# A change to a kernel

A Trainium2 kernel in raw Bass. Each change is traced through the code before it is run; then its result is given, and at the end why.

## The inputs

From the reference program:

~~~python
D_MODEL = 1024
BATCH = 1
SEQ = 256
DEPTH = 1
CHUNK = 64
Q_BLOCK = 128
SB_HEAD_DIM = 64
SB_HEADS = D_MODEL // 128
SB_WIDTH = SB_HEADS * SB_HEAD_DIM
SSM_WIDTH = D_MODEL // 2
SSM_GROUP = 16
SSM_GROUPS = SSM_WIDTH // SSM_GROUP
SSM_STATE = 64
N_MEM = 256
XA_HEADS = 4
XA_HEAD_DIM = D_MODEL // XA_HEADS
D_FF = 11 * D_MODEL // 4
CONV_WIDTH = 3
RMS_EPS = 1e-6
IN_WIDTH = 3 * SB_WIDTH + SSM_WIDTH + 2 * D_MODEL
D_MIX = D_MODEL
D_MLSTM = D_MIX // 2
N_MLSTM_HEADS = 4
DH_MLSTM = D_MLSTM // N_MLSTM_HEADS
CONV_W = 4
D_GMLP = D_MIX - D_MLSTM
N_GMLP_GROUPS = 8
DG_GMLP = D_GMLP // N_GMLP_GROUPS
GMLP_BLOCK = 128
D_IN = 4 * D_MLSTM + 2 * N_MLSTM_HEADS + 2 * D_GMLP
N_EXPERT_GROUPS = 4
EXPERTS_PER_GROUP = 8
N_EXPERTS = N_EXPERT_GROUPS * EXPERTS_PER_GROUP
TOP_K = 2
D_FF_EXPERT = 512
MOE_BLOCK = 128
EPS = 1e-6
_drawn_inputs = setup_inputs
def setup_inputs(seed=0):
    out = dict(first_inputs(seed))
    for name, value in second_inputs(seed + 1).items():
        if name != "x":
            out[name + "_2"] = value
    return out
def setup_inputs(seed=0):
    import zlib
    import numpy as np
    out = dict(_drawn_inputs(seed))
    spreads = {}
    factors = {'b_gate': 7.304,
     'ssm_a_re': 8.0,
     'ssm_b_re': 3.189,
     'ssm_b_im': 3.04,
     'ssm_c_re': 2.862,
     'ssm_c_im': 2.847,
     'ssm_b_glu': 6.614,
     'ffn_conv_b': 4.994,
     'norm1_g_2': 3.528,
     'b_igate_2': 8.0,
     'g_mlstm_out_2': 4.148,
     'g_gmlp_v_2': 8.0,
     'b_spatial_2': 8.0,
     'g_gmlp_out_2': 6.251,
     'norm2_g_2': 4.044,
     'b_router_group_2': 8.0,
     'b_router_expert_2': 4.932,
     'final_g_2': 2.917}
    for name, (base, spread) in spreads.items():
        noise = np.random.default_rng([zlib.crc32(name.encode()), seed]).standard_normal(out[name].shape)
        drawn = base * np.exp(spread * noise) if base else spread * noise
        out[name] = __import__('jax').numpy.asarray(drawn.astype(out[name].dtype))
    for name, factor in factors.items():
        out[name] = (out[name] * factor).astype(out[name].dtype)
    return out
~~~

## The kernel

This version passes the check below. Parts that the changes do not touch are left out, as marked.

~~~python
from contextlib import ExitStack
import numpy as np
import concourse.bass as bass
from concourse import mybir
ALU = mybir.AluOpType
ACT = mybir.ActivationFunctionType
F32 = mybir.dt.float32
I32 = mybir.dt.int32
F32R = mybir.dt.float32r
AX = mybir.AxisListType
P = 128
D = 1024
T = 256
KT = D // P
TT = T // P
RING = 6
SPLIT_RING = 4
UNIT = 8 * P
EPS = 1e-6
# ... lines 20 to 26 left out
NE = 32
EG = 8
NG = 4
CAP = 64
MAXR = T // CAP
PAIRS = NE // 2
FE = 512
# ... lines 34 to 71 left out
def high_freed(m):
    if m < EARLY_SPLITS:
        return m - SPLIT_RING if m >= SPLIT_RING else None
# ... lines 75 to 93 stand in the diff
        self.at = {key: n for n, (key, _) in enumerate(plan)}
    def bank(self, key):
        return self.banks[self.at[key] % len(self.banks)]
    def claim(self, pe, key):
        before = self.at[key] - len(self.banks)
        if before >= 0:
            pe.wait_ge(*self.read(self.plan[before][0]))
    def read(self, key):
        reader = self.plan[self.at[key]][1]
        semaphore, start, step = self.freed[reader]
        return semaphore, start + step * sum(r == reader for _, r in self.plan[:self.at[key] + 1])
def program(nc, dram, out):
    with ExitStack() as ctx:
        def sb(name, shape, dt=F32):
            return ctx.enter_context(nc.sbuf_tensor(name, shape, dt))
        def sem(name):
            return ctx.enter_context(nc.semaphore(name))
# ... lines 111 to 117 left out
        sq = sb("sq", [P, KT, T])
        ident = sb("ident", [P, P])
        ones = sb("ones", [P, P])
        tri = sb("tri", [P, P])
        before = sb("before", [P, P])
# ... lines 123 to 127 left out
        cols = sb("cols", [P, NCOLS])
        hb = sb("hb", [P, 24])
        ms = sb("ms", [P, 24])
        ri = sb("ri", [P, 24], I32)
        rstd = sb("rstd", [P, 24])
# ... lines 133 to 136 left out
        bbd = sb("bbd", [P, 2, 4, P])
        def view(start, *shape, parts=P):
            n = int(np.prod(shape))
            v = arena[0:parts, start:start + n]
            if len(shape) == 1:
                return v
            names = "abcd"[:len(shape)]
            sizes = {names[i]: shape[i] for i in range(len(shape))}
            return v.rearrange(f"p ({' '.join(names)}) -> p {' '.join(names)}", **sizes)
# ... lines 146 to 162 left out
        zm, az, sp, w1 = view(25600, 384), view(25984, 384), view(26368, 384), view(26752, 384)
# ... lines 164 to 168 left out
        mem = view(28160, KT, T)
# ... lines 170 to 201 left out
        gm = view(19456, 4, T)
# ... lines 203 to 209 stand in the diff
        rsm = view(2480, TT, 16)
# ... lines 211 to 215 left out
        first = view(2680, EG)
        selw = view(2688, TT, NE)
        selm = view(2752, TT, NE)
        rank = view(2816, TT, MAXR * NE + 4)
        wall = view(3080, TT, MAXR * NE + 4)
        gat = view(3344, TT, 2 * CAP)
        scw = view(3600, TT, 2 * CAP)
        scwT = rounded("scatter_turned", 3856, [P, T])
        xg = view(4112, KT, 2 * CAP)
        gate_th = view(5136, FE)
        act_ = view(5648, FE)
# ... lines 227 to 235 stand in the diff
            return ring[:, n:n + 2].rearrange("p a n -> p (a n)")
        held = [view(24576 + 2 * UNIT * n, 2 * UNIT) for n in range(3)]
        held += [view(16384 + 2 * UNIT * n, 2 * UNIT) for n in range(4)]
# ... lines 239 to 245 stand in the diff
        landed = [sem(f"landed{i}") for i in range(RING)]
        expert_in = [sem(f"expert_in{i}") for i in range(HELD)]
        expert_used = sem("expert_used")
# ... lines 249 to 251 left out
        s_par2, s_par3 = sem("mixer2_params_in"), sem("router_params_in")
        s_out = sem("out_stored")
# ... lines 254 to 256 left out
        squares, sums, scales, spread = sem("squares_ready"), sem("sums_ready"), sem("scales_ready"), sem("spread_ready")
        scaled, rb_ready = sem("post_scaled"), sem("spread_copied")
        h_ready, x_ready = sem("h_ready"), sem("x_ready")
        act_chain, dve_chain, pool_chain = sem("act_chain"), sem("dve_chain"), sem("pool_chain")
        p_freed = {"act": sem("pbank_freed_act"), "dve": sem("pbank_freed_dve")}
        x_freed = {"act": sem("xbank_freed_act"), "dve": sem("xbank_freed_dve")}
# ... lines 263 to 276 left out
        if_done, if_ready, if_ln, if_rows, em_ready = (sem("if_done"), sem("if_ready"), sem("if_ln"),
# ... lines 278 to 283 left out
        xg_high_in, xg_low_in = sem("gained_high"), sem("gained_low")
# ... lines 285 to 300 stand in the diff
        pplan += [(("gate", i), "act") for i in range(8)] + [(("glu", i), "act") for i in range(2)]
# ... lines 302 to 308 left out
        pplan += [(("ug", i), "act") for i in range(2)] + [(("o2", 0), "act")]
# ... lines 310 to 315 stand in the diff
                xplan += [(("bu", 2 * r), "dve"), (("z", r), "dve")]
# ... lines 317 to 330 left out
        xplan += [(("s2", 0), "dve"), (("s2", 1), "dve"), (("hspread", 0), "op32"), (("hspread", 1), "op32")]
        xplan += [(("num", 0), "dve"), (("num", 1), "dve"), (("rows", 2), "decay"), (("rows", 3), "decay")]
# ... lines 333 to 339 stand in the diff
            start = COLS[name][0] + i
            return cols[:, start:start + 1]
        block = ctx.enter_context(nc.Block())
        @block.sync
        def _(sp):
            for half in range(2):
                some = slice(half * KT // 2, (half + 1) * KT // 2)
                sp.dma_start(x[:, some], dram["xT"][:, some]).then_inc(s_x[half], 16)
            for n in range(RING):
                sp.dma_start(ring[:, n], dram["stream"][n]).then_inc(landed[n], 16)
            sp.wait_ge(bbd_zeroed, 1)
            for g in range(8):
                for c in range(2):
                    sp.dma_start(bbd[16 * g:16 * g + 16, c, :, (g % 2) * 64:(g % 2) * 64 + 64],
                                 dram["ssm_b"][16 * g:16 * g + 16, c]).then_inc(s_par, 16)
            sp.dma_start(craw[:], dram["ssm_c"]).then_inc(s_par, 16)
            stream = dram["stream"]
            with sp.Fori(1, DENSE // RING) as i:
                for s in range(RING):
                    sp.wait_ge(used, RING * i + (s + 1 - RING))
                    sp.dma_start(ring[:, s], stream[bass.ds(RING * i + s, 1)].rearrange("a p n -> p (a n)")
                                 ).then_inc(landed[s], 16)
            experts = dram["experts"]
            sp.wait_ge(op_low, KT)
            for s in range(3, 9):
# ... lines 365 to 392 stand in the diff
            n = [0]
            def link(ins):
                n[0] += 1
                ins.then_inc(pool_chain, 1)
                pool.wait_ge(pool_chain, n[0])
# ... lines 398 to 400 left out
            pool.dma_start(mem, dram["memT"]).then_inc(s_mem, 16)
            pool.memset(bbd[:], 0.0).then_inc(bbd_zeroed, 1)
# ... lines 403 to 425 left out
            pool.dma_start(mixw, dram["mixw"]).then_inc(s_par2, 16)
            for g in range(2):
                pool.dma_start(bsp[64 * g:64 * g + 64], bass.AP(
                    tensor=dram["bsp"].tensor, offset=g * P, ap=[[0, 64], [2 * P, 4], [1, P]])).then_inc(s_par2, 16)
            pool.dma_start(w_if, dram["w_if"]).then_inc(s_par2, 16)
            pool.dma_start(b_if, dram["b_if"]).then_inc(s_par2, 16)
            pool.dma_start(w_r, dram["w_r"]).then_inc(s_par3, 16)
            pool.dma_start(b_r, bass.AP(tensor=dram["b_r"].tensor, offset=0, ap=[[0, P], [1, 36]])
                           ).then_inc(s_par3, 16)
        @block.scalar
        def _(act):
            n = [0]
            def link(ins):
                n[0] += 1
                ins.then_inc(act_chain, 1)
                act.wait_ge(act_chain, n[0])
            def square_input(norm, src, ready=None, dst=sq):
                if norm:
                    act.wait_ge(sums, norm)
                for i in range(4):
                    if ready is not None:
                        act.wait_ge(x_ready, ready + i + 1)
                    act.activation(dst[:, 2 * i:2 * i + 2], src[:, 2 * i:2 * i + 2], ACT.Square).then_inc(squares, 1)
# ... lines 449 to 475 left out
            def two(v, i):
                return v[:, 2 * i:2 * i + 2].rearrange("p a t -> p (a t)")
# ... lines 478 to 587 left out
            for i in range(8 + 1):
                if i < 8:
# ... lines 590 to 592 left out
                    act.activation(prob[:, i % 2], xb.bank(("sc", i))[:, 0:T], ACT.Exp, bias=sm[:, 0, i:i + 1],
                                   accum_out=sm[:, 1, i:i + 1]).then_inc(x_freed["act"], 1)
# ... lines 595 to 702 left out
            act.copy(gT, xb.bank(("gT", 0))[:, 0:2 * TT * MH].rearrange("p (c a b) -> p c a b", c=2, a=TT)
                     ).then_inc(x_freed["act"], 1)
# ... lines 705 to 714 left out
            act.activation(sq[:, 4:8], gm, ACT.Square).then_inc(hsq, 1)
# ... lines 716 to 725 left out
            def head_squares(i):
                act.wait_ge(hm_ready, 2 * i + 2)
                act.activation(two(sq, i), two(hm, i), ACT.Square).then_inc(hsq, 1)
# ... lines 729 to 736 left out
            operand_high(yh[:, 2:4], h[:, 2:4], 2)
# ... lines 738 to 775 stand in the diff
            def link(ins):
                n[0] += 1
                ins.then_inc(dve_chain, 1)
                dve.wait_ge(dve_chain, n[0])
            def two(v, i):
                return v[:, 2 * i:2 * i + 2].rearrange("p a t -> p (a t)")
            def ts(o, a, s1, op0, s2=None, op1=None):
                if op1 is None:
                    return dve.tensor_scalar(o, a, s1, None, op0)
                return dve.tensor_scalar(o, a, s1, s2, op0, op1)
            def tt_(o, a, b, op):
                return dve.tensor_tensor(o, a, b, op)
            def stt(o, a, s1, b, op0, op1):
                return dve.scalar_tensor_tensor(out=o, in0=a, scalar=s1, in1=b, op0=op0, op1=op1)
            def rsqrt(w, at=0):
                a, y, t = ms[:, at:at + w], rstd[:, at:at + w], rt[:, at:at + w]
                link(ts(ri[:, at:at + w], a.bitcast(I32), 1, ALU.logical_shift_right))
                link(ts(y.bitcast(I32), ri[:, at:at + w], -1, ALU.mult, RSQRT_SEED, ALU.add))
                for step in range(3):
                    if w == TT:
                        for c in range(w):
                            ins = stt(t[:, c:c + 1], y[:, c:c + 1], a[:, c:c + 1], y[:, c:c + 1], ALU.mult, ALU.mult)
                        link(ins)
                    else:
                        link(tt_(t, a, y, ALU.mult))
                        link(tt_(t, t, y, ALU.mult))
                    ins = stt(y, t, 1.5, y, ALU.add, ALU.mult)
                    if step < 2:
                        link(ins)
                return ins
            def norm_scale(norm):
                dve.wait_ge(sums, norm + 1)
                link(ts(ms[:, 0:TT], STAT[:, 0:TT], -0.5 / D, ALU.mult, -0.5 * EPS, ALU.add))
                rsqrt(TT).then_inc(scales, 1)
            def normed(norm, src, dst, done):
                dve.wait_ge(spread, norm + 1)
                for k in range(KT):
                    stt(dst[:, k], src[:, k], col(NORMS[norm], k), STAT[:, T:2 * T], ALU.mult, ALU.mult
                        ).then_inc(done, 1)
# ... lines 815 to 1245 left out
            weights_low("out2", 7)
# ... lines 1247 to 1271 stand in the diff
            def pick(values, w, where, best, tmp):
# ... lines 1273 to 1282 left out
            ts(r_[0], r_[5], -1.0, ALU.mult).then_inc(rt_max, 1)
# ... lines 1284 to 1288 left out
            tt_(r_[3], r_[12], r_[7], ALU.subtract).then_inc(rt_max, 1)
# ... lines 1290 to 1305 left out
            dve.tensor_reduce(cnt[:, 0:1], bank[:, 2 * NE:3 * NE], AX.X, ALU.max).then_inc(x_freed["dve"], 1)
            dve.wait_ge(*xb.read(("rank", 0)))
            link(stt(lmask, selm, -1.0, lmask, ALU.add, ALU.add))
            def places(r):
                dve.tensor_copy(wall[:, :, NE * r:NE * r + NE], selw)
                link(ts(rank[:, :, NE * r:NE * r + NE], lmask, float(-CAP * r), ALU.add))
            def gather_matrix(first_column):
# ... lines 1313 to 1319 stand in the diff
            link(ts(cnt[:, 1:2], cnt[:, 0:1], CAP + 0.5, ALU.is_gt, 1.0, ALU.add))
            for r in range(2, MAXR):
                link(ts(cnt[:, 2:3], cnt[:, 0:1], CAP * r + 0.5, ALU.is_gt))
                link(tt_(cnt[:, 1:2], cnt[:, 1:2], cnt[:, 2:3], ALU.add))
# ... lines 1324 to 1365 stand in the diff
                k = UNIT_AT[key]
                pe.wait_ge(landed[k % RING], 16 * (k // RING + 1))
                return ring[:, k % RING]
            def mm(o, a, b, start, stop):
                return pe.matmul(o, a, b, start=start, stop=stop, skip_group_check=True)
# ... lines 1371 to 1379 left out
            def norm_sum(norm, i):
                src = msq if norm == 1 else sq
                pe.wait_ge(squares, 4 * norm + i + 1)
                for k in range(2 * i, 2 * i + 2):
                    for tt in range(TT):
                        ins = mm(STAT[:, tt:tt + 1], src[:, k, tt * P:tt * P + P], ones[:, 0:1],
                                 k == 0 and tt == 0, k == KT - 1)
                if i == 3:
                    ins.then_inc(sums, 1)
            def norm_sums(norm, first=0, beside=None):
                for i in range(first, 4):
                    norm_sum(norm, i)
                if beside is not None:
                    beside()
                norm_spread(norm)
            def norm_spread(norm):
                pe.wait_ge(scales, norm + 1)
# ... lines 1397 to 1689 left out
            pe.wait_ge(*xb.read(("gT", 0)))
# ... lines 1691 to 1722 left out
            def out_tiles(n_, tiles):
                w_high, w_low = split_unit(("out2", n_))
                o = pb.bank(("out2", n_ // 2))[:, (n_ % 2) * T:(n_ % 2) * T + T]
                for k in tiles:
                    pe.wait_ge(op_low, (k - 4 if k >= 4 else k + 4) + 1)
                    tile = slice(k * P, k * P + P)
# ... lines 1729 to 1734 stand in the diff
            head_values(2)
# ... lines 1736 to 1746 left out
            for i in range(2, 4):
                pb.claim(pe, ("out2", i))
# ... lines 1749 to 1776 stand in the diff
            mm(o[:, 0:NE], before[:], selm[:, 0], True, True)
            mm(o[:, NE:2 * NE], before[:], selm[:, 1], True, False)
# ... lines 1779 to 1850 stand in the diff
# ... lines 1851 to 1856 left out
def lay_out(a):
# ... lines 1858 to 1874 left out
    experts = np.empty((PAIRS, PER_PAIR, P, 2, UNIT), np.float32)
# ... lines 1876 to 1878 left out
    def column(v):
        return v.reshape(-1, P).T
# ... lines 1881 to 1887 stand in the diff
# ... lines 1888 to 1895 left out
    return {
# ... lines 1897 to 1906 left out
        "w_if": np.concatenate([win2[:, 2048:2052], np.zeros((D, 28), np.float32), win2[:, 2052:2056]], axis=1
                               ).reshape(KT, P, 36).transpose(1, 0, 2),
# ... lines 1909 to 1914 stand in the diff
# ... lines 1915 to 1917 left out
# ... lines 1918 to 1924 stand in the diff
~~~

## The check

Each version is built for the chip and then run in the instruction-level simulator with its race detector on. The run must end, and the outputs must be finite and agree with the reference within bounds. A version can fail by a data race, a semaphore race, a deadlock, NaN or inf, wrong values, a read of memory that it has not written, or a refusal by the build. The simulator fills memory that was never written with NaN and refuses most reads of bytes that still belong to an earlier tile.

## Change 1, to the kernel above

~~~diff
--- before.py
+++ after.py
@@ -75,19 +75,20 @@
     return max(m - LATE_RING, EARLY_SPLITS - 1)
 PER_PAIR = 12
 LOADS = PAIRS * PER_PAIR
-HELD = 16
+HELD = 19
 EARLY_LOADS = (6, 10, 14)
-BODY = 4
+IN_SLOT = [len(range(s, LOADS, HELD)) for s in range(HELD)]
 assert DENSE % RING == 0
-assert LOADS % HELD == 0 and BODY * PER_PAIR % HELD == 0 and PAIRS % BODY == 0
 COLS = {}
 for name, width in (("mix_pre", 8), ("mix_post", 8), ("xa_pre", 8), ("xa_post", 8), ("mem", 8), ("ffn_pre", 8),
-                    ("ffn_post", 8), ("norm1", 8), ("norm2", 8), ("final", 8), ("b_gate", 16), ("d", 4),
+                    ("ffn_post", 8), ("norm1", 8), ("norm2", 8), ("b_gate", 16), ("d", 4),
                     ("b_glu", 4), ("conv0", 44), ("conv1", 44), ("conv2", 44), ("conv_b", 44), ("qk0", 8),
                     ("qk1", 8), ("qk2", 8), ("qk3", 8), ("g_mlstm", 4), ("g_v", 4), ("g_gmlp", 4)):
     COLS[name] = sum(w for _, w in COLS.values()), width
 NCOLS = sum(w for _, w in COLS.values())
-NORMS = ["mix_pre", "mem", "mix_post", "xa_pre", "xa_post", "ffn_pre", "ffn_post", "norm1", "norm2", "final"]
+NORMS = ["mix_pre", "mem", "mix_post", "xa_pre", "xa_post", "ffn_pre", "ffn_post", "norm1", "norm2"]
+def total(r, per_round, n):
+    return n if r is None else r * per_round + n
 class BankRing:
     def __init__(self, banks, plan, freed):
         self.banks, self.plan, self.freed = banks, plan, freed
@@ -203,7 +204,7 @@
         bsp = view(20480, 4, P)
         ifr = view(20992, 10, T, parts=MH)
         w_if = bbd[:].rearrange("p a b c -> p (a b c)")[:, 0:KT * 36].rearrange("p (k c) -> p k c", k=KT)
-        xtok = view(0, TT, D)
+        xres = view(0, TT, D)
         w_r = view(30720, KT, 36)
         b_r = view(31008, 36)
         lg = view(2400, TT, 36)
@@ -227,9 +228,11 @@
         hx = view(6160, FE)
         hT = view(6672, FE // P, 2 * CAP)
         ygh, ygl = rounded("yg_high_part", 12288, [P, D]), rounded("yg_low_part", 13312, [P, D])
+        scrap = view(5136, 4, 512)
         cnt = view(7696, 4)
-        zero = view(7184, 512)
         w_slot = view(7700, 1)
+        tsum = view(7704, 2, TT)
+        final_row = bbd[:].rearrange("p a b c -> p (a b c)")
         def parts_double(n):
             return parts[:, n * UNIT:(n + 2) * UNIT]
         def ring_double(n):
@@ -239,7 +242,9 @@
         held += [view(8192 + 2 * UNIT * n, 2 * UNIT) for n in range(2)]
         held += [parts_double(2), ring_double(0), parts_double(4), ring_double(2), parts_double(0), ring_double(4)]
         held += [view(14336, 2 * UNIT)]
+        held += [v[:].rearrange("p k t -> p (k t)") for v in (sq, h, x)]
         assert len(held) == HELD
+        result = held[0].rearrange("p (a d) -> p a d", a=TT)
         rounds = sb("rounds", [1, 1], I32)
         psum = [ctx.enter_context(nc.psum_tensor(f"psum{i}", [P, 512], F32)) for i in range(8)]
         STAT = psum[7]
@@ -285,16 +290,19 @@
         vn_ready = sem("v_norm_ready")
         vsq, vb_ready, mix_done, gm_ready = sem("v_squares"), sem("vb_ready"), sem("mix_done"), sem("gm_ready")
         hsum, hscale, hspread = sem("head_sums"), sem("head_scales"), sem("head_spread")
-        tr_done, lg_done = sem("tok_turned"), sem("logits_done")
+        lg_done = sem("logits_done")
         rt_max, rt_exp, sel_ready, rank_done = (sem("router_max"), sem("router_exp"), sem("sel_ready"),
                                                 sem("rank_done"))
-        rounds_ready, y_zeroed = sem("rounds_ready"), sem("y_zeroed")
+        rounds_ready = sem("rounds_ready")
+        tok_sums, xres_ready, final_in = sem("token_sums"), sem("residual_rows"), sem("final_gain_in")
+        w_r_gained = sem("router_weights_gained")
+        down_half, y_gained = sem("down_first_half"), sem("result_gained")
         g_ready, gath_done, xg_low, xg_high = sem("gather_ready"), sem("gather_done"), sem("xg_low"), sem("xg_high")
         hid_th, hx_ready, hT_done, hT_ready = sem("expert_tanh"), sem("hx_ready"), sem("hT_done"), sem("hT_ready")
         scw_ready, scwT_done, scwT_ready = sem("scatter_ready"), sem("scatterT_done"), sem("scatterT_ready")
         yg_low, yg_high = sem("yg_low"), sem("yg_high")
         silu_done = sem("silu_done")
-        moe_done, res_ready = sem("moe_done"), sem("result_ready")
+        y_rows, res_ready = sem("y_rows"), (sem("result_lower_ready"), sem("result_upper_ready"))
         pplan = [(("u", i), "act") for i in range(2)] + [(("q", i), "act") for i in range(2)]
         pplan += [(("k", i), "act") for i in range(2)] + [(("v", i), "act") for i in range(2)]
         pplan += [(("xk", i), "act") for i in range(4)] + [(("xv", i), "act") for i in range(2)]
@@ -310,6 +318,8 @@
         pplan += [(("qk2", p), "act") for p in QK_ORDER] + [(("o2", 1), "act")]
         pplan += [(("out2", i), "dve") for i in range(4)]
         pb = BankRing(psum[0:4], pplan, {who: (s, 0, 1) for who, s in p_freed.items()})
+        ybank = [[pb.bank(("out2", 0)), pb.bank(("out2", 2))], [pb.bank(("out2", 1)), STAT]]
+        dbank = [psum[6], pb.bank(("out2", 3))]
         xplan = []
         for r in range(HEADS + 1):
             if r < HEADS:
@@ -333,7 +343,7 @@
         xplan += [(("hsum", 1), "dve"), (("s2", 2), "dve"), (("s2", 3), "dve")]
         xplan += [(("num", 2), "dve"), (("num", 3), "dve"), (("hspread", 2), "op32")]
         xplan += [(("hsum", 2), "dve"), (("hspread", 3), "op32")]
-        xplan += [(("lg", 0), "dve")] + [(("tr", i), "act") for i in range(4)] + [(("rank", 0), "dve")]
+        xplan += [(("lg", 0), "dve"), (("rank", 0), "dve")]
         xb = BankRing(psum[4:7], xplan, {"act": (x_freed["act"], 0, 1), "dve": (x_freed["dve"], 0, 1),
                                          "op32": (op32, 4 * KT, 2), "decay": (dec_in, 0, 1)})
         def col(name, i=0):
@@ -365,28 +375,32 @@
                 if s == 7:
                     sp.wait_ge(used, UNIT_AT["o2", 3] + 1)
                 sp.dma_start(held[s], experts[s]).then_inc(expert_in[s], 16)
-            for s in range(9, HELD):
+            for s in (16, 17):
+                sp.dma_start(held[s], experts[s]).then_inc(expert_in[s], 16)
+            for s in range(9, 16):
                 if s in (9, 11, 13):
                     sp.wait_ge(used, UNIT_AT["out2", s - 6] + 1)
                 sp.dma_start(held[s], experts[s]).then_inc(expert_in[s], 16)
-            with sp.Fori(1, LOADS // HELD) as i:
-                for s in range(HELD):
-                    sp.wait_ge(expert_used, HELD * i + (s + 1 - HELD))
-                    sp.dma_start(held[s], experts[bass.ds(HELD * i + s, 1)].rearrange("a p n -> p (a n)")
-                                 ).then_inc(expert_in[s], 16)
+            sp.wait_ge(if_done, 1)
+            sp.dma_start(final_row, bass.AP(tensor=dram["final_g"].tensor, offset=0, ap=[[0, P], [1, D]])
+                         ).then_inc(final_in, 16)
+            sp.wait_ge(y_rows, 4)
+            sp.wait_ge(lg_done, 1)
+            sp.dma_start(held[18], experts[18]).then_inc(expert_in[18], 16)
+            for n in range(HELD, LOADS):
+                sp.wait_ge(expert_used, n + 1 - HELD)
+                sp.dma_start(held[n % HELD], experts[n]).then_inc(expert_in[n % HELD], 16)
             sp.wait_ge(rounds_ready, 1)
             n_rounds = sp.value_load(rounds[0:1, 0:1], min_val=1, max_val=MAXR)
             with sp.If(n_rounds > 1):
                 with sp.Fori(1, n_rounds) as r:
-                    with sp.Fori(0, LOADS // HELD) as i:
-                        for s in range(HELD):
-                            sp.wait_ge(expert_used, r * LOADS + HELD * i + (s + 1 - HELD))
-                            sp.dma_start(held[s], experts[bass.ds(HELD * i + s, 1)].rearrange("a p n -> p (a n)")
-                                         ).then_inc(expert_in[s], 16)
-            for half in range(2):
-                some = slice(half * KT // 2, (half + 1) * KT // 2)
-                sp.wait_ge(res_ready, (half + 1) * KT // 2)
-                sp.dma_start(out[:, some], x[:, some]).then_inc(s_out, 16)
+                    for n in range(LOADS):
+                        last = n - HELD if n >= HELD else max(range(n, LOADS, HELD)) - LOADS
+                        sp.wait_ge(expert_used, r * LOADS + (last + 1))
+                        sp.dma_start(held[n % HELD], experts[n]).then_inc(expert_in[n % HELD], 16)
+            for tt in range(TT):
+                sp.wait_ge(res_ready[tt], 2)
+                sp.dma_start(out[:, tt], result[:, tt]).then_inc(s_out, 16)
             sp.wait_ge(s_out, 32)
         @block.gpsimd
         def _(pool):
@@ -738,38 +752,59 @@
             act.wait_ge(hsum, 3)
             act.wait_ge(sums, 8)
             weights_high(DENSE)
+            def residual_rows(i):
+                act.copy(xres[:, i % 2, (i // 2) * 512:(i // 2) * 512 + 512], ybank[i % 2][i // 2][:]
+                         ).then_inc(xres_ready, 1)
             for i in range(4):
-                act.wait_ge(x_ready, 12 + i + 1)
-                act.activation(two(sq, i), two(x, i), ACT.Square).then_inc(squares, 1)
-            for i in range(4):
-                act.wait_ge(tr_done, i + 1)
-                act.copy(xtok[:, i // 2, (i % 2) * 512:(i % 2) * 512 + 512], xb.bank(("tr", i))[:]
-                         ).then_inc(x_freed["act"], 1)
+                act.wait_ge(y_rows, i + 1)
+                act.activation(scrap[:, i], ybank[i % 2][i // 2][:], ACT.Square, accum_out=tsum[:, i // 2, i % 2:i % 2 + 1]
+                               ).then_inc(tok_sums, 1)
+                if i < 2:
+                    residual_rows(i)
+            for i in range(2, 4):
+                residual_rows(i)
             act.wait_ge(rt_max, 1)
             for tt in range(TT):
                 act.activation(rsm[:, tt, 8:12], lg[:, tt, 0:NG], ACT.Exp, bias=rsm[:, tt, 0:1],
                                accum_out=rsm[:, tt, 1:2]).then_inc(rt_exp, 1)
             act.wait_ge(rt_max, 2)
             act.activation(rsm[:, :, 4], rsm[:, :, 3], ACT.Exp).then_inc(rt_exp, 1)
+            def gathered_lower(r, p):
+                act.wait_ge(gath_done, total(r, 2 * PAIRS, 2 * p + 1))
+                for k in range(4):
+                    ins = act.mul(xg[:, k], dbank[0][:, k * P:k * P + P], col("norm2", k))
+                ins.then_inc(xg_low, 1)
+            def experts_of_round(r):
+                gathered_lower(r, 0)
+                for p in range(PAIRS):
+                    act.wait_ge(expert_used, total(r, LOADS, PER_PAIR * p + KT))
+                    if p or r is not None:
+                        act.wait_ge(hx_ready, total(r, PAIRS, p))
+                    act.activation(gate_th, psum[4][:], ACT.Tanh, scale=0.5).then_inc(hid_th, 1)
+                    if p + 1 < PAIRS:
+                        gathered_lower(r, p + 1)
+                    act.wait_ge(hT_done, total(r, PAIRS, p + 1))
+                    act.copy(hT.rearrange("p f c -> p (f c)"), psum[4][:]).then_inc(hT_ready, 1)
+                    act.wait_ge(scwT_ready, total(r, PAIRS, p + 1))
+                    act.wait_ge(down_half, total(r, PAIRS, p + 1))
+                    act.mul(ygh[:, 0:512], dbank[0][:], w_slot).then_inc(yg_high, 1)
+                    act.wait_ge(expert_used, total(r, LOADS, PER_PAIR * p + PER_PAIR))
+                    act.mul(ygh[:, 512:1024], dbank[1][:], w_slot).then_inc(yg_high, 1)
             act.wait_ge(rounds_ready, 1)
-            n_bodies = act.value_load(rounds[0:1, 0:1], min_val=1, max_val=MAXR) * (PAIRS // BODY)
-            xg0 = xg[:, 0:4].rearrange("p k c -> p (k c)")
-            act.wait_ge(gath_done, 1)
-            act.copy(xg0, psum[6][:]).then_inc(xg_low, 1)
-            with act.Fori(0, n_bodies) as it:
-                for b in range(BODY):
-                    act.wait_ge(expert_used, it * (BODY * PER_PAIR) + (PER_PAIR * b + KT))
-                    act.wait_ge(hx_ready, it * BODY + (b + 1))
-                    act.activation(gate_th, psum[4][:], ACT.Tanh, scale=0.5).then_inc(hid_th, 1)
-                    act.wait_ge(gath_done, it * (2 * BODY) + (2 * b + 3))
-                    act.copy(xg0, psum[6][:]).then_inc(xg_low, 1)
-                    act.wait_ge(hT_done, it * BODY + (b + 1))
-                    act.copy(hT.rearrange("p f c -> p (f c)"), psum[4][:]).then_inc(hT_ready, 1)
-                    act.wait_ge(scwT_ready, it * BODY + (b + 2))
-                    act.wait_ge(expert_used, it * (BODY * PER_PAIR) + (PER_PAIR * b + PER_PAIR))
-                    for c in range(2):
-                        act.mul(ygh[:, c * 512:c * 512 + 512], psum[6 + c][:], w_slot).then_inc(yg_high, 1)
-            square_input(9, x, 16)
+            n_rounds = act.value_load(rounds[0:1, 0:1], min_val=1, max_val=MAXR)
+            experts_of_round(None)
+            with act.If(n_rounds > 1):
+                with act.Fori(1, n_rounds) as r:
+                    experts_of_round(r)
+            for i in range(4):
+                act.wait_ge(y_rows, n_rounds * 4 + (i + 1))
+                act.activation(scrap[:, i], ybank[i % 2][i // 2][:], ACT.Square, accum_out=tsum[:, i // 2, i % 2:i % 2 + 1]
+                               ).then_inc(tok_sums, 1)
+            act.wait_ge(scales, 9)
+            act.wait_ge(y_gained, 4)
+            for c in range(2):
+                act.mul(result[:, 1, c * 512:c * 512 + 512], result[:, 1, c * 512:c * 512 + 512], rstd[:, 1:2]
+                        ).then_inc(res_ready[1], 1)
         @block.vector
         def _(dve):
             n = [0]
@@ -1247,25 +1282,27 @@
             link(ts(first, slots[:, 0:EG], -1.0, ALU.mult, float(EG), ALU.add))
             link(dve.memset(rank, -1.0))
             link(dve.memset(wall, 0.0))
-            dve.memset(zero, 0.0).then_inc(y_zeroed, 1)
-            dve.wait_ge(y_zeroed, 1)
-            dve.tensor_copy(scwT[:], zero[:, 0:T]).then_inc(scwT_ready, 1)
-            dve.memset(hT, 0.0).then_inc(hT_ready, 1)
-            dve.memset(hx, 0.0).then_inc(hx_ready, 1)
+            dve.wait_ge(s_par3, 32)
+            link(tt_(w_r, w_r, cols[:, COLS["norm2"][0]:COLS["norm2"][0] + KT].unsqueeze(2).to_broadcast([P, KT, 36]),
+                     ALU.mult))
+            dve.nop().then_inc(w_r_gained, 1)
             for i in range(4):
                 dve.wait_ge(used, UNIT_AT[("out2", 2 * i + 1)] + 1)
                 if i == 0:
                     dve.wait_ge(x_ready, done_x[0])
                 tt_(two(x, i), two(x, i), pb.bank(("out2", i))[:], ALU.add).then_inc(x_ready, 1)
-            norm_scale(8)
-            normed(8, x, h, h_ready)
-            for c in range(2):
-                dve.tensor_copy(ygh[:, c * 512:c * 512 + 512], zero).then_inc(yg_high, 1)
-                dve.tensor_copy(ygl[:, c * 512:c * 512 + 512], zero).then_inc(yg_low, 1)
-            dve.wait_ge(s_par3, 32)
+            def token_scale(first_sum):
+                dve.wait_ge(tok_sums, first_sum + 2)
+                link(ts(ms[:, 0:TT], tsum[:, 0], -0.5 / D, ALU.mult, -0.5 * EPS, ALU.add))
+                dve.wait_ge(tok_sums, first_sum + 4)
+                link(stt(ms[:, 0:TT], tsum[:, 1], -0.5 / D, ms[:, 0:TT], ALU.mult, ALU.add))
+                return rsqrt(TT)
+            link(token_scale(0))
             dve.wait_ge(lg_done, 1)
-            logits = xb.bank(("lg", 0))[:, 0:64 * TT].rearrange("p (a c) -> p a c", a=TT)[:, :, 0:36]
-            tt_(lg, logits, b_r.unsqueeze(1).to_broadcast([P, TT, 36]), ALU.add).then_inc(x_freed["dve"], 1)
+            for tt in range(TT):
+                ins = stt(lg[:, tt], xb.bank(("lg", 0))[:, 64 * tt:64 * tt + 36], rstd[:, tt:tt + 1], b_r, ALU.mult,
+                          ALU.add)
+            ins.then_inc(x_freed["dve"], 1)
             dve.wait_ge(*xb.read(("lg", 0)))
             def over(values, w):
                 return values.unsqueeze(2).to_broadcast([P, TT, w])
@@ -1313,7 +1350,8 @@
                 for e in range(2):
                     for tt in range(TT):
                         ins = ts(gat[:, tt, CAP * e:CAP * e + CAP], slots[:],
-                                 rank[:, tt, bass.ds(first_column + e, 1)], ALU.is_equal)
+                                 rank[:, tt, bass.ds(first_column + e, 1)], ALU.is_equal, rstd[:, tt:tt + 1],
+                                 ALU.mult)
                 ins.then_inc(g_ready, 1)
             places(0)
             gather_matrix(0)
@@ -1324,42 +1362,58 @@
             dve.tensor_copy(rounds[0:1, 0:1], cnt[0:1, 1:2]).then_inc(rounds_ready, 1)
             for r in range(1, MAXR):
                 places(r)
-            dve.wait_ge(rounds_ready, 1)
-            n_bodies = dve.value_load(rounds[0:1, 0:1], min_val=1, max_val=MAXR) * (PAIRS // BODY)
-            xg1 = xg[:, 4:8].rearrange("p k c -> p (k c)")
-            dve.wait_ge(gath_done, 2)
-            dve.tensor_copy(xg1, psum[7][:]).then_inc(xg_high, 1)
-            with dve.Fori(0, n_bodies) as it:
-                for b in range(BODY):
-                    dve.wait_ge(gath_done, it * (2 * BODY) + (2 * b + 2))
-                    gather_matrix(it * (2 * BODY) + (2 * b + 2))
-                    dve.wait_ge(scwT_ready, it * BODY + (b + 1))
+            upper_gain = cols[:, COLS["norm2"][0] + 4:COLS["norm2"][0] + 8].unsqueeze(2).to_broadcast([P, 4, P])
+            def gathered_upper(r, p):
+                dve.wait_ge(gath_done, total(r, 2 * PAIRS, 2 * p + 2))
+                tt_(xg[:, 4:8], dbank[1][:].rearrange("p (k c) -> p k c", k=4), upper_gain, ALU.mult
+                    ).then_inc(xg_high, 1)
+            def experts_of_round(r):
+                if r is not None:
+                    dve.wait_ge(gath_done, r * (2 * PAIRS))
+                    gather_matrix(r * NE)
+                gathered_upper(r, 0)
+                for p in range(PAIRS):
+                    if p + 1 < PAIRS:
+                        gather_matrix(total(r, NE, 2 * p + 2))
+                    if p or r is not None:
+                        dve.wait_ge(scwT_ready, total(r, PAIRS, p))
                     for e in range(2):
                         for tt in range(TT):
-                            column = bass.ds(it * (2 * BODY) + (2 * b + e), 1)
+                            column = bass.ds(total(r, NE, 2 * p + e), 1)
                             ins = ts(scw[:, tt, CAP * e:CAP * e + CAP], slots[:], rank[:, tt, column],
                                      ALU.is_equal, wall[:, tt, column], ALU.mult)
                     ins.then_inc(scw_ready, 1)
-                    dve.wait_ge(hid_th, it * BODY + (b + 1))
+                    dve.wait_ge(hid_th, total(r, PAIRS, p + 1))
                     stt(act_, gate_th, 1.0, psum[4][:], ALU.add, ALU.mult).then_inc(silu_done, 1)
-                    dve.wait_ge(silu_done, it * BODY + (b + 1))
+                    dve.wait_ge(silu_done, total(r, PAIRS, p + 1))
                     stt(hx, act_, 0.5, psum[5][:], ALU.mult, ALU.mult).then_inc(hx_ready, 1)
-                    dve.wait_ge(gath_done, it * (2 * BODY) + (2 * b + 4))
-                    dve.tensor_copy(xg1, psum[7][:]).then_inc(xg_high, 1)
-                    dve.wait_ge(scwT_done, it * BODY + (b + 1))
+                    if p + 1 < PAIRS:
+                        gathered_upper(r, p + 1)
+                    dve.wait_ge(scwT_done, total(r, PAIRS, p + 1))
                     dve.tensor_reduce(w_slot, psum[5][:, 0:T], AX.X, ALU.add)
                     ts(scwT[:], psum[5][:, 0:T], 0.0, ALU.not_equal).then_inc(scwT_ready, 1)
                     for c in range(2):
-                        dve.wait_ge(yg_high, it * (2 * BODY) + (2 * b + c + 3))
+                        dve.wait_ge(yg_high, total(r, 2 * PAIRS, 2 * p + c + 1))
                         some = slice(c * 512, c * 512 + 512)
-                        stt(ygl[:, some], psum[6 + c][:], w_slot, ygh[:, some].bitcast(F32), ALU.mult, ALU.subtract
+                        stt(ygl[:, some], dbank[c][:], w_slot, ygh[:, some].bitcast(F32), ALU.mult, ALU.subtract
                             ).then_inc(yg_low, 1)
+            dve.wait_ge(rounds_ready, 1)
+            n_rounds = dve.value_load(rounds[0:1, 0:1], min_val=1, max_val=MAXR)
+            experts_of_round(None)
+            with dve.If(n_rounds > 1):
+                with dve.Fori(1, n_rounds) as r:
+                    experts_of_round(r)
+            dve.wait_ge(final_in, 16)
             for i in range(4):
-                dve.wait_ge(moe_done, i + 1)
-                tt_(two(x, i), two(x, i), psum[i][:], ALU.add).then_inc(x_ready, 1)
-            norm_scale(9)
-            dve.wait_ge(x_ready, 20)
-            normed(9, x, x, res_ready)
+                dve.wait_ge(y_rows, n_rounds * 4 + (i + 1))
+                some = slice((i // 2) * 512, (i // 2) * 512 + 512)
+                tt_(result[:, i % 2, some], ybank[i % 2][i // 2][:], final_row[:, some], ALU.mult).then_inc(y_gained, 1)
+            token_scale(4).then_inc(scales, 1)
+            dve.wait_ge(scales, 9)
+            dve.wait_ge(y_gained, 4)
+            for c in range(2):
+                some = slice(c * 512, c * 512 + 512)
+                ts(result[:, 0, some], result[:, 0, some], rstd[:, 0:1], ALU.mult).then_inc(res_ready[0], 1)
         @block.tensor
         def _(pe):
             def unit(key):
@@ -1729,6 +1783,17 @@
                     ins = mm_split(o, (w_high[:, tile], w_low[:, tile]), (yh[:, k], yl[:, k]), k == 4 and n_ % 2 == 0,
                                    k == 3)
                 return ins
+            def turn(k, first):
+                for tt in range(TT):
+                    ins = mm(ybank[tt][k // 4][:, (k % 4) * P:(k % 4) * P + P], x[:, k, tt * P:tt * P + P], ident[:],
+                             first, k % 4 == 3)
+                    if k % 4 == 3:
+                        ins.then_inc(y_rows, 1)
+            def token_logits(k):
+                for tt in range(TT):
+                    ins = mm(xb.bank(("lg", 0))[:, 64 * tt:64 * tt + 36], x[:, k, tt * P:tt * P + P], w_r[:, k],
+                             k == 0 and tt == 0, k == KT - 1)
+                return ins
             pb.claim(pe, ("out2", 0))
             out_tiles(0, range(4, 8))
             out_tiles(1, range(4, 8))
@@ -1749,28 +1814,24 @@
                 for c in range(2):
                     out_tiles(2 * i + c, (4, 5, 6, 7, 0, 1, 2, 3)).then_inc(used, 1)
                 if i == 2:
-                    norm_sum(8, 0)
-                    norm_sum(8, 1)
-            norm_sum(8, 2)
-            norm_sums(8, 3)
-            pe.wait_ge(h_ready, 48)
-            xb.claim(pe, ("lg", 0))
-            pe.wait_ge(s_par3, 32)
-            for tt in range(TT):
-                for k in range(KT):
-                    ins = mm(xb.bank(("lg", 0))[:, 64 * tt:64 * tt + 36], h[:, k, tt * P:tt * P + P], w_r[:, k],
-                             k == 0, k == KT - 1)
+                    pe.wait_ge(x_ready, 14)
+                    for k in range(4):
+                        turn(k, k == 0)
+                    xb.claim(pe, ("lg", 0))
+                    pe.wait_ge(w_r_gained, 1)
+                    for k in range(4):
+                        token_logits(k)
+            pe.wait_ge(x_ready, 15)
+            for k in range(4, 6):
+                turn(k, k == 4)
+            for k in range(4, 6):
+                token_logits(k)
+            pe.wait_ge(x_ready, 16)
+            for k in range(6, 8):
+                turn(k, False)
+            for k in range(6, 8):
+                ins = token_logits(k)
             ins.then_inc(lg_done, 1)
-            for i in range(4):
-                xb.claim(pe, ("tr", i))
-                for k in range(4):
-                    ins = pe.transpose(xb.bank(("tr", i))[:, k * P:k * P + P],
-                                       h[:, 4 * (i % 2) + k, (i // 2) * P:(i // 2) * P + P], ident[:])
-                ins.then_inc(tr_done, 1)
-            pe.wait_ge(y_zeroed, 1)
-            pe.wait_ge(x_ready, 16)
-            for i in range(4):
-                mm(psum[i][:], ident[:], zero, True, True)
             xb.claim(pe, ("rank", 0))
             pe.wait_ge(sel_ready, 1)
             o = xb.bank(("rank", 0))
@@ -1779,72 +1840,87 @@
             mm(o[:, NE:2 * NE], ones[:], selm[:, 0], False, True)
             mm(o[:, 2 * NE:3 * NE], ones[:], selm[:, 0], True, False)
             mm(o[:, 2 * NE:3 * NE], ones[:], selm[:, 1], False, True).then_inc(rank_done, 1)
-            pe.wait_ge(*xb.read(("tr", 3)))
+            pe.wait_ge(*xb.read(("lg", 0)))
             pe.wait_ge(*xb.read(("rank", 0)))
+            pe.wait_ge(xres_ready, 4)
             def gather():
                 for k in range(KT):
                     c = (k % 4) * 2 * CAP
                     for tt in range(TT):
-                        ins = mm(psum[6 + k // 4][:, c:c + 2 * CAP], xtok[:, tt, k * P:k * P + P], gat[:, tt],
+                        ins = mm(dbank[k // 4][:, c:c + 2 * CAP], xres[:, tt, k * P:k * P + P], gat[:, tt],
                                  tt == 0, tt == 1)
                     if k % 4 == 3:
                         ins.then_inc(gath_done, 1)
-            def scatter(last=False):
-                for k in range(KT):
-                    o = psum[k // 2][:, (k % 2) * T:(k % 2) * T + T]
-                    tile = slice(k * P, k * P + P)
-                    mm(o, ygh[:, tile], scwT[:], False, False)
-                    ins = mm(o, ygl[:, tile], scwT[:], False, True)
-                    if last and k % 2:
-                        ins.then_inc(moe_done, 1)
-            def double(it, b, d):
-                n = PER_PAIR * b + d
-                pe.wait_ge(expert_in[n % HELD], it * (16 * BODY * PER_PAIR // HELD) + 16 * (n // HELD + 1))
-                return held[n % HELD]
+            def scatter(c, last=False):
+                some = slice(c * 512, c * 512 + 512)
+                for tt in range(TT):
+                    tile = slice(tt * P, tt * P + P)
+                    mm(ybank[tt][c][:], scwT[:, tile], ygh[:, some], False, False)
+                    ins = mm(ybank[tt][c][:], scwT[:, tile], ygl[:, some], False, True)
+                    if last:
+                        ins.then_inc(y_rows, 1)
+            def double(r, n):
+                s = n % HELD
+                pe.wait_ge(expert_in[s], total(r, 16 * IN_SLOT[s], 16 * (n // HELD + 1)))
+                return held[s]
             half = (slice(0, CAP), slice(CAP, 2 * CAP))
-            pe.wait_ge(g_ready, 1)
-            gather()
-            pe.wait_ge(rounds_ready, 1)
-            n_rounds = pe.value_load(rounds[0:1, 0:1], min_val=1, max_val=MAXR)
-            with pe.Fori(0, n_rounds * (PAIRS // BODY)) as it:
-                for b in range(BODY):
-                    pe.wait_ge(xg_low, it * BODY + (b + 1))
-                    pe.wait_ge(xg_high, it * BODY + (b + 1))
-                    pe.wait_ge(hT_ready, it * BODY + (b + 1))
-                    pe.wait_ge(scwT_ready, it * BODY + (b + 1))
+            def experts_of_round(r):
+                if r is not None:
+                    pe.wait_ge(yg_low, r * (2 * PAIRS))
+                pe.wait_ge(g_ready, total(r, PAIRS, 1))
+                gather()
+                for p in range(PAIRS):
+                    pe.wait_ge(xg_low, total(r, PAIRS, p + 1))
+                    pe.wait_ge(xg_high, total(r, PAIRS, p + 1))
+                    if p or r is not None:
+                        pe.wait_ge(hT_ready, total(r, PAIRS, p))
+                        pe.wait_ge(scwT_ready, total(r, PAIRS, p))
                     for k in range(KT):
-                        w = double(it, b, k)
+                        w = double(r, PER_PAIR * p + k)
                         for c in range(2):
                             for e in range(2):
                                 a = e * UNIT + c * FE
                                 ins = mm(psum[4 + c][half[e]], xg[:, k, half[e]], w[:, a:a + FE], k == 0, k == KT - 1)
                         ins.then_inc(expert_used, 1)
-                    pe.wait_ge(g_ready, it * BODY + (b + 2))
-                    pe.wait_ge(yg_low, it * (2 * BODY) + (2 * b + 2))
-                    gather()
-                    scatter()
-                    pe.wait_ge(hx_ready, it * BODY + (b + 2))
+                    if p:
+                        pe.wait_ge(yg_low, total(r, 2 * PAIRS, 2 * p))
+                    if p + 1 < PAIRS:
+                        pe.wait_ge(g_ready, total(r, PAIRS, p + 2))
+                        gather()
+                    if p:
+                        scatter(0)
+                        scatter(1)
+                    pe.wait_ge(hx_ready, total(r, PAIRS, p + 1))
                     for f in range(FE // P):
                         ins = pe.transpose(psum[4][:, f * P:f * P + P], hx[:, f * P:f * P + P], ident[:])
                     ins.then_inc(hT_done, 1)
-                    pe.wait_ge(scw_ready, it * BODY + (b + 1))
+                    pe.wait_ge(scw_ready, total(r, PAIRS, p + 1))
                     for tt in range(TT):
                         ins = pe.transpose(psum[5][:, tt * P:tt * P + P], scw[:, tt], ident[:])
                     ins.then_inc(scwT_done, 1)
-                    pe.wait_ge(xg_low, it * BODY + (b + 2))
-                    pe.wait_ge(xg_high, it * BODY + (b + 2))
-                    pe.wait_ge(hT_ready, it * BODY + (b + 2))
+                    if p + 1 < PAIRS:
+                        pe.wait_ge(xg_low, total(r, PAIRS, p + 2))
+                        pe.wait_ge(xg_high, total(r, PAIRS, p + 2))
+                    pe.wait_ge(hT_ready, total(r, PAIRS, p + 1))
                     for f in range(FE // P):
-                        w = double(it, b, KT + f)
+                        w = double(r, PER_PAIR * p + KT + f)
                         for c in range(2):
                             for e in range(2):
                                 a = e * UNIT + c * 512
-                                ins = mm(psum[6 + c][half[e]], hT[:, f, half[e]], w[:, a:a + 512], f == 0,
+                                ins = mm(dbank[c][half[e]], hT[:, f, half[e]], w[:, a:a + 512], f == 0,
                                          f == FE // P - 1)
+                            if f == FE // P - 1 and c == 0:
+                                ins.then_inc(down_half, 1)
                         ins.then_inc(expert_used, 1)
-            pe.wait_ge(yg_low, n_rounds * (2 * PAIRS) + 2)
-            scatter(True)
-            norm_sums(9)
+                for c in range(2):
+                    pe.wait_ge(yg_low, total(r, 2 * PAIRS, 2 * PAIRS - 1 + c))
+                    scatter(c, True)
+            experts_of_round(None)
+            pe.wait_ge(rounds_ready, 1)
+            n_rounds = pe.value_load(rounds[0:1, 0:1], min_val=1, max_val=MAXR)
+            with pe.If(n_rounds > 1):
+                with pe.Fori(1, n_rounds) as r:
+                    experts_of_round(r)
 def tiles_of(w):
     k, n = w.shape
     return w.reshape(k // P, P, n // P, P).transpose(2, 1, 0, 3).reshape(n // P, P, k)
@@ -1881,7 +1957,7 @@
     vectors = {
         "mix_pre": a["norm_mix_pre"], "mix_post": a["norm_mix_post"], "xa_pre": a["norm_xa_pre"],
         "xa_post": a["norm_xa_post"], "mem": a["norm_mem"], "ffn_pre": a["norm_ffn_pre"],
-        "ffn_post": a["norm_ffn_post"], "norm1": a["norm1_g_2"], "norm2": a["norm2_g_2"], "final": a["final_g_2"],
+        "ffn_post": a["norm_ffn_post"], "norm1": a["norm1_g_2"], "norm2": a["norm2_g_2"],
         "b_gate": a["b_gate"], "d": a["ssm_d"], "b_glu": a["ssm_b_glu"], "conv0": a["ffn_conv_w"][0, 0],
         "conv1": a["ffn_conv_w"][0, 1], "conv2": a["ffn_conv_w"][0, 2], "conv_b": a["ffn_conv_b"],
         "qk0": a["conv_qk_2"][0, 0], "qk1": a["conv_qk_2"][0, 1], "qk2": a["conv_qk_2"][0, 2],
@@ -1909,6 +1985,7 @@
         "b_if": np.concatenate([a["b_igate_2"][0], np.zeros(28, np.float32), a["b_fgate_2"][0]])[:, None],
         "w_r": np.concatenate([a["w_router_group_2"][0], a["w_router_expert_2"][0]], axis=1
                               ).reshape(KT, P, 36).transpose(1, 0, 2),
+        "final_g": a["final_g_2"],
         "b_r": np.concatenate([a["b_router_group_2"][0], a["b_router_expert_2"][0]]),
     }
 def kernel(**inputs):
@@ -1918,7 +1995,7 @@
     nc = bacc.Bacc("TRN2", target_bir_lowering=False, num_devices=1)
     dram = {k: nc.dram_tensor(f"in_{k}", v.shape, mybir.dt.from_np(v.dtype), kind="ExternalInput").ap()
             for k, v in laid.items()}
-    out = nc.dram_tensor("out_y", (P, KT, T), F32, kind="ExternalOutput").ap()
+    out = nc.dram_tensor("out_y", (P, TT, D), F32, kind="ExternalOutput").ap()
     program(nc, dram, out)
     got = run_bass_kernel_spmd(nc, [{f"in_{k}": v for k, v in laid.items()}], core_ids=[0]).results[0]["out_y"]
-    return got.reshape(P, KT, T).transpose(2, 1, 0).reshape(1, T, D)
+    return got.reshape(P, TT, D).transpose(1, 0, 2).reshape(1, T, D)
~~~

### Trace

1. The diff, in order.
- `HELD` 16 to 19; `IN_SLOT`; column "final" dropped; `total`.
- `xtok` becomes `xres`; `scrap`, `tsum`, `final_row` (over `bbd`) and `result` (over `held[0]`) are added; `held` gains `sq`, `h`, `x`.
- Semaphores `y_rows`, `tok_sums`, `xres_ready`, `w_r_gained`, `down_half`, `y_gained`, `final_in`, and two `res_ready`.
- `ybank` and `dbank` regroup PSUM; `xplan` loses the four "tr" entries.
- SP: loads unrolled. ACT, DVE, PE: initial copies removed, expert loop unrolled by pair, later rounds under `If`.
- PE: `turn`, `token_logits`, and `scatter` into token rows. Host: `final_g` and output layout.

2. Slots. `held` has 3+4+2+6+1 = 16 views, plus three of 8*256 = 2048 columns: 19. 192 = 19*10+2, so slots 0 and 1 take 11 loads and the others 10, as `IN_SLOT` gives. Load 19 waits `expert_used` 1, load 100 waits 82, load 191 waits 173. In round 1, n=0 gives `last` = 190-192 = -2, so the wait is 191, the use of load 190. n=18 gives 189-192 = -3, so 190. PE waits 16*IN_SLOT[s] per round plus 16*(n//19+1). The counts agree.

3. Are `sq`, `h`, `x` free when filled? Slots 16 and 17 follow `op_low` 8. `out_tiles` uses 1..8, so 8 is every low operand of mixer 2, and the head squares and sums feed those operands. The removed `normed(8, x, h...)` was the later use of `h`. Slot 18 waits `y_rows` 4 and `lg_done` 1, after the last `turn` and `token_logits`. PE itself waited `x_ready` 16, covering DVE's last write to `x`. Closed on the printed lines; intermediate uses of `sq` are left out.

4. `final_row` overwrites `bbd`, whose first 288 columns are `w_if`. SP waits `if_done` 1; the increment is left out. DVE waits `final_in` 16 before the read.

5. Early writes to `xres` (0..2048) and `scrap` (5136..7184), while `out_tiles` 6 and 7 may still read `yh`/`yl`. Their views are left out. Slot 15 (14336..16384) waits for `out2` 7, and the old code wrote `ygh` (12288..) only after `out2`; this is consistent with the operands lying there. No printed overlap appears. `scrap` lies over `gate_th`, `act_`, `hx`, `hT`, and ends where the old `zero` began. DVE's first `act_` write follows `hid_th`, after the scrap writes on ACT, a FIFO engine. `tsum` takes 7704..7708, past `w_slot`.

6. Turning. `turn(k, k == 0)` waits `x_ready` 14, so x chunks 0 and 1 are complete and banks `out2` 0 and 1 have been read. k=4,5 waits 15 and writes bank `out2` 2 and STAT; k=6,7 waits 16. Does one start per bank suffice? The Trainium skill's PSUM page says the first flag clears the bank's bits, and an unflagged write then overwrites clear columns. k=1..3 therefore land fresh, and later scatters add onto x. `token_logits` interleaves two column groups and starts only at k=0, tt=0; a second start would have cleared the first group's bits, and there is none.

7. `w_r` is multiplied by the gain after `s_par3` 32. `link` waits for completion before `dve.nop()` increments, so the nop does not run ahead. PE's wait for `x_ready` 14 mid-loop needs DVE past `weights_low("out2", 7)`, as the old `norm_sum(8, 1)` did through the squares of x. No new cycle appears there.

8. Token statistics. ACT i handles bank `[i%2][i//2]`, writes `tsum[:, i//2, i%2]` and the same xres half. DVE adds both halves with waits 2 and 4. `gat` carries rstd and `xg` takes norm2, so the gathered value is normalized. PE waits `xres_ready` 4, `lg` and `rank` before `gather`. `rank` claims after `hsum` 2, three entries earlier. `dbank[1]` was last read by the add behind `x_ready` 16.

9. Pair 0: PE waits `g_ready` 1 and gathers; ACT waits `gath_done` 1, DVE 2; PE waits `xg_low` and `xg_high` 1, runs 8 doubles, waits `g_ready` 2, gathers again. DVE issued that matrix before waiting `hid_th`. ACT waits 3 for the next lower half. PE transposes after `hx_ready` 1. No initial zeros are needed because p=0 skips `scatter`. Pair 7: `yg_low` 14 precedes overwriting dbank, ygh and ygl; `scwT_done` 8 follows the scatter of pair 6. Pair 15: no gather; `scatter(0)` waits 31 and `scatter(1)` 32. Per round `g_ready` gains 1+15 = 16 and `gath_done` 32. Round 1 starts with `gath_done` 32 and `yg_low` 32. All balance.

10. `down_half` is put on the c=0, f=3 matmul, and `expert_used` on the c=1 one. ACT reads `dbank[0]` while PE writes `dbank[1]`: different banks. DVE follows each `yg_high`. Closed.

11. Final part. `y_rows` is 4 plus 4 per round; with one round the waits are 5..8, in the order (c, tt) that `scatter` issues. `held[0]` has no reader left by 5, since PE matmuls complete in order. `scales` 9 follows eight earlier norms. Operands: DVE takes one PSUM and one SBUF input. `res_ready[tt]` gets 2 each.

12. Do ACT and DVE meet in one bank? Both wait `y_rows, n_rounds * 4 + (i + 1)` and read `ybank[i % 2][i // 2]`: ACT for Square, DVE for `result`. Nothing orders these reads. The skill's PSUM page says even two reads of one bank and quadrant by different engines collide on the chip. As a memory hazard there is no writer: PE's last write is behind `y_rows`, so both values are defined. Whether the simulator's detector counts read against read is not settled by the printed lines. This remains open.

13. Weighing. Counts, slots, bank bits and operand rules close, with no certain fault on every schedule. The riskiest new access is the refill of `x` as slot 18, closed by `sp.wait_ge(y_rows, 4)` with `sp.wait_ge(lg_done, 1)`. The double read in step 12 is the main residual, followed by the hidden arena views. The forecast is a pass, with a bank conflict as the likeliest failure.

Verdict before the run: it passes the check (chance of passing: 69 in 100).

### Result

The version failed with a data race.

~~~text
PsumBankConflict: PSUM bank conflict (core 0): Activation READ(psum2) and the earlier DVE READ(psum2) both use PSUM bank 2, partitions 0-31, and nothing orders them: the earlier instruction is DVE instruction #1382 and engine Activation is only synchronized with DVE instructions through #1380.
Prior Instruction I-6886 : DVE TensorTensor wait:S[y_rows]>=R[DVE_tmp_6883] out=[dt.float32@arena_set+24576:[[31136, 128], [1, 512]]] in=[dt.float32@psum2_set:[[512, 128], [1, 512]], dt.float32@bbd_set:[[1024, 128], [1, 512]]] op=AluOpType.mult  update:S[result_gained]++1
Current Instruction I-3132 : ACT Activation wait:S[y_rows]>=R[Activation_tmp_3129] out=[dt.float32@arena_set+5136:[[31136, 128], [1, 512]], dt.float32@arena_set+7704:[[31136, 128], [1, 1]]] in=[dt.float32@psum2_set:[[512, 128], [1, 512]], 0, 1, 0] func=ActivationFunctionType.Square  update:S[token_sums]++1
~~~

## Trying a fix

Step 12 found this fault. The message is its pair at i = 0: DVE's I-6886 and Activation's I-3132 both read psum2, which is `ybank[0][0]`, after only `y_rows`. The repair tried here orders DVE's read behind ACT's `tok_sums` increment for the same i.

~~~diff
--- before.py
+++ after.py
@@ -1407,4 +1407,5 @@
             for i in range(4):
                 dve.wait_ge(y_rows, n_rounds * 4 + (i + 1))
+                dve.wait_ge(tok_sums, 4 + (i + 1))
                 some = slice((i // 2) * 512, (i // 2) * 512 + 512)
                 tt_(result[:, i % 2, some], ybank[i % 2][i // 2][:], final_row[:, some], ALU.mult).then_inc(y_gained, 1)
~~~

The first statistics pass adds 4 to `tok_sums` and the last adds one per bank, so counts 5 to 8 put each DVE read behind ACT's read of that bank. ACT's four squares need only `y_rows`, and it waits for `scales` and `y_gained` afterwards, so no cycle forms. In the expert loop, where ACT and DVE read the same values of a bank, `hid_th` and `yg_high` put DVE's reads behind ACT's. What remains is a fault in the last scaling or wrong values that the early stop hid. Chance of passing: 87 in 100.

The patched version passed the check.

The run confirms the order: each DVE read of a bank now follows ACT's read of that bank, and no deadlock, later fault or wrong value appeared; the patched version was not run on a chip. The patch cures the fault and keeps the change. It gives up DVE reading a bank before ACT; the `y_rows` wait that it leaves is now implied. ACT could instead have waited for `y_gained`.

## Why change 1 failed

Rule: two engines may not use one PSUM bank and quadrant at once, reads included. The Trainium skill's PSUM page states it.

Before the change only DVE read these banks at the end. It added them into `x`, and ACT's `square_input(9, x, 16)` read SBUF behind `x_ready`.

A chip could be harmed too, where the two reads overlap: the page measures `PSUM_COLLISION` for ScalarE-read with VectorE-read, with mostly wrong data for overlapping readers.

The trace in hindsight. Step 12 found the exact pair and cited the rule, then left the step open because the detector's view "is not settled by the printed lines". That remark is true, since the check's text names a data race and does not mention bank conflicts, but the hazard itself was settled: the cited page says "reads against reads included". The remark that "there is no writer" is true, but to conclude from it that "both values are defined" is to apply the rule for ordinary memory; in a PSUM bank two overlapping reads can spoil each other's data. Before its last read of a bank DVE had waited for no `tok_sums` count above 4, which the first pass reaches, and ACT had not waited for `y_gained`. This was visible before the run.

Step 13 then ranked the `x` refill as the riskiest access and forecast a pass, although step 12 held an unordered pair. Step 11 checked DVE's operands and the `y_rows` counts but not its partner on the bank. Step 4 reached no closing line for the overwrite of `w_if`, because the `if_done` increment is left out; the patched version passed with that line unchanged. The slot numbers of step 2 hold.

To carry over. When a change lets ScalarE and VectorE both read a PSUM bank, look for a completion wait from one reader to the other, direct or through another engine. Reads alone conflict per bank and quadrant, so the absence of a writer closes nothing.
